# A change to a kernel

A Trainium2 kernel in raw Bass. Each change is traced through the code before it is run; then its result is given, and at the end why.

## The inputs

From the reference program:

~~~python
D_MODEL = 2048
BATCH = 1
SEQ = 256
DEPTH = 1
CHUNK = 64
N_META = 16
CONV_WIDTH = D_MODEL // 2
CONV_GROUPS = 8
CONV_KERNEL = 31
HEAD_DIM = 128
N_DELTA_HEADS = (D_MODEL // 2) // HEAD_DIM
DELTA_WIDTH = N_DELTA_HEADS * HEAD_DIM
SHORT_CONV = 4
MIX_WIDTH = CONV_WIDTH + DELTA_WIDTH
N_GROUPS = 4
EXPERTS_PER_GROUP = 8
N_EXPERTS = N_GROUPS * EXPERTS_PER_GROUP
TOP_K = 2
D_EXPERT = 512
EPS = 1e-6
IN_COLS = 2 * CONV_WIDTH + 4 * DELTA_WIDTH + 2 * N_DELTA_HEADS
kernel_name = 'hybrid_conformer_deltanet_hmoe'
_drawn_inputs = setup_inputs
def setup_inputs(seed: int = 0) -> dict:
    key = jax.random.key(seed)
    ks = jax.random.split(key, 24)
    f32 = jnp.float32
    def nrm(k, shape, scale):
        return jax.random.normal(k, shape, f32) * scale
    dt = jnp.exp(jax.random.uniform(ks[9], (DEPTH, N_DELTA_HEADS), f32, math.log(1e-3), math.log(1e-1)))
    return {
        'x': nrm(ks[0], (BATCH, SEQ, D_MODEL), 1.0),
        'meta': nrm(ks[1], (N_META, D_MODEL), 1.0),
        'attn_norm': 1.0 + nrm(ks[2], (DEPTH, D_MODEL), 0.02),
        'w_in': nrm(ks[3], (DEPTH, D_MODEL, IN_COLS), D_MODEL ** -0.5),
        'conv_dw_w': nrm(ks[4], (DEPTH, CONV_KERNEL, CONV_WIDTH), CONV_KERNEL ** -0.5),
        'conv_dw_b': nrm(ks[5], (DEPTH, CONV_WIDTH), 0.02),
        'conv_ln_g': 1.0 + nrm(ks[6], (DEPTH, CONV_WIDTH), 0.02),
        'conv_ln_b': nrm(ks[7], (DEPTH, CONV_WIDTH), 0.02),
        'short_conv_w': nrm(ks[8], (DEPTH, SHORT_CONV, 3 * DELTA_WIDTH), SHORT_CONV ** -0.5),
        'a_log': jnp.log(jax.random.uniform(ks[10], (DEPTH, N_DELTA_HEADS), f32, 1.0, 16.0)),
        'dt_bias': dt + jnp.log(-jnp.expm1(-dt)),
        'delta_norm_g': 1.0 + nrm(ks[11], (DEPTH, HEAD_DIM), 0.02),
        'w_out': nrm(ks[12], (DEPTH, MIX_WIDTH, D_MODEL), MIX_WIDTH ** -0.5),
        'ffn_norm': 1.0 + nrm(ks[13], (DEPTH, D_MODEL), 0.02),
        'w_group': nrm(ks[14], (DEPTH, D_MODEL, N_GROUPS), D_MODEL ** -0.5),
        'b_group': nrm(ks[15], (DEPTH, N_GROUPS), 0.01),
        'w_router': nrm(ks[16], (DEPTH, D_MODEL, N_EXPERTS), D_MODEL ** -0.5),
        'b_router': nrm(ks[17], (DEPTH, N_EXPERTS), 0.01),
        'w_gate': nrm(ks[18], (DEPTH, N_EXPERTS, D_MODEL, D_EXPERT), D_MODEL ** -0.5),
        'w_up': nrm(ks[19], (DEPTH, N_EXPERTS, D_MODEL, D_EXPERT), D_MODEL ** -0.5),
        'w_down': nrm(ks[20], (DEPTH, N_EXPERTS, D_EXPERT, D_MODEL), D_EXPERT ** -0.5),
        'final_norm': 1.0 + nrm(ks[21], (D_MODEL,), 0.02),
    }
def setup_inputs(seed=0):
    import zlib
    import numpy as np
    out = dict(_drawn_inputs(seed))
    spreads = {}
    factors = {'attn_norm': 3.403,
     'conv_ln_g': 12.531,
     'conv_ln_b': 24.536,
     'delta_norm_g': 3.714,
     'ffn_norm': 2.875,
     'b_group': 177.141,
     'b_router': 5.294,
     'final_norm': 21.144,
     'conv_dw_b': 3.368}
    for name, (base, spread) in spreads.items():
        noise = np.random.default_rng([zlib.crc32(name.encode()), seed]).standard_normal(out[name].shape)
        drawn = base * np.exp(spread * noise) if base else spread * noise
        out[name] = jnp.asarray(drawn.astype(out[name].dtype))
    for name, factor in factors.items():
        out[name] = (out[name] * factor).astype(out[name].dtype)
    return out
~~~

## The kernel

This version passes the check below. Parts that the changes do not touch are left out, as marked.

~~~python
from contextlib import ExitStack
import concourse.bass as bass
import numpy as np
from concourse import mybir
F32 = mybir.dt.float32
I32 = mybir.dt.int32
U32 = mybir.dt.uint32
ALU = mybir.AluOpType
ACT = mybir.ActivationFunctionType
AX = mybir.AxisListType.X
P = 128
D = 2048
KD = D // P
META = 16
SEQ = 256
TT = SEQ // P
T = META + SEQ
HD = 128
NH = 8
CW = 1024
TAPS = 31
SHORT = 4
# ... lines 23 to 29 left out
EPS = 1e-6
# ... lines 31 to 35 left out
PAIRS = NE // 2
AS_FREED = 16
# ... lines 38 to 46 stand in the diff
    cst = np.zeros((P, C_END), np.float32)
    cst[:, C_ID:C_ID + P] = i == j
# ... lines 49 to 51 left out
    cst[:, C_ONE:C_ONE + P] = 1
    cst[:, C_I64:C_I64 + CAP] = np.arange(CAP)
# ... lines 54 to 59 stand in the diff
    return cst, masks.reshape(P, -1)
def n_levels(c):
    return 4 if c == 0 else 7
# ... lines 63 to 83 left out
JOIN = len(LEVELS) - 1
PE_AT, ACT_AT, DVE_AT, POOL_AT = (delta_counts(e) for e in ("pe", "act", "dve", "pool"))
# ... lines 86 to 104 left out
TILES = tile_order()
LAST_C = [max(n for n, tl in enumerate(TILES) if tl[0] == "c" and tl[1] % 8 // 4 == hh) for hh in range(2)]
LAST_V = [max(n for n, tl in enumerate(TILES) if tl[0] == "c" and tl[1] // 4 == 4 + hh) for hh in range(2)]
C_ORDER = [tl[1] for tl in TILES if tl[0] == "c"]
# ... lines 109 to 119 left out
    for c, hh in GROUPS:
        q = max(q, 4 * ((LAST_C[hh] + 1) if c else (LAST_V[hh] + 2)) + 2)
        for event in delta_events("pe", c):
# ... lines 123 to 142 left out
def hybrid_kernel(nc, x, meta, attn_norm, w_in, conv_dw_w, conv_dw_b, conv_ln_g, conv_ln_b, short_conv_w,
                  a_log, dt_bias, delta_norm_g, w_out, ffn_norm, w_group, b_group, w_router, b_router,
                  w_gate, w_up, w_down, final_norm, cst_in, masks_in, out):
    with ExitStack() as ctx:
# ... lines 147 to 154 left out
        region_s = sb("region_s", 1536)
        region_m = sb("region_m", 4096 + 4 * T + BANK)
        cst = sb("cst", C_END)
# ... lines 158 to 166 left out
        small = sb("small", 416)
        rounds_i = sb("rounds_i", 2, I32)
        idx_u = sb("idx_u", 32, U32)
        banks = [ctx.enter_context(nc.psum_tensor(f"bank{i}", [P, BANK], F32))[:, :] for i in range(8)]
        slot = [ring[:, SLOT * s:SLOT * (s + 1)] for s in range(SLOTS)]
        region_q, region_y = region_qy[:, 0:QKV * (T + 3)], region_qy[:, QKV * (T + 3):]
        gate_e, conv_acc = region_m[:, 4096:4096 + 2 * T], region_m[:, 4096 + 2 * T:4096 + 4 * T]
# ... lines 174 to 176 left out
        ident, upper, lower = cst[:, C_ID:C_ID + P], cst[:, C_UP:C_UP + P], cst[:, C_LOW:C_LOW + P]
        supper, ones = cst[:, C_SUP:C_SUP + P], cst[:, C_ONE:C_ONE + P]
        mask3 = masks[:, :].rearrange("p (l n) -> p l n", n=P)
        g_attn, g_ffn, g_delta = cols[:, 0:16], cols[:, 16:32], cols[:, 32:33]
# ... lines 181 to 186 left out
        raw = region_q.rearrange("p (c t) -> p c t", t=T + 3)
        glu = region_y.rearrange("p (c t) -> p c t", t=HISTORY + T)
        mixT = region_m[:, 0:4096].rearrange("p (c t) -> p c t", t=SEQ)
        def temp(n, base=region_h):
            return base[:, BANK * n:BANK * (n + 1)].rearrange("p (h n) -> p h n", h=4)
        k_tok, r_tok, scratch, decay, att, ug, x_inv, y_inv = (temp(n) for n in range(8))
        rhs_part = rows[:, :].rearrange("p (h n) -> p h n", h=4)
        state = region_s[:, 0:1024].rearrange("p (h n) -> p h n", h=8)
        lmask = [temp(2, region_s), lmask1.rearrange("p (h n) -> p h n", h=4)]
        w_tok = lmask[1]
        o_tok = ug
        h_res = region_h[:, :].rearrange("p (t n) -> p t n", t=TT)
        un = region_u[:, 0:4096].rearrange("p (t n) -> p t n", t=TT)
        uTf = [region_s[:, BANK * i:BANK * (i + 1)].rearrange("p (k t) -> p k t", k=4) for i in range(2)]
# ... lines 201 to 209 stand in the diff
        ypair = region_m[:, 2816:4864]
        hs = region_s[:, 0:FE // 2]
# ... lines 212 to 222 left out
        ba_tok = small[:, 8:56].rearrange("p (c n) -> p c n", c=3)
        beta = small[:, 56:80].rearrange("p (c n) -> p c n", c=3)
        gdec = small[:, 80:104].rearrange("p (c n) -> p c n", c=3)
# ... lines 226 to 228 left out
        egs = small[:, 160:232].rearrange("p (c n) -> p c n", c=3)
        kk, rk, qq, rq = (small[:, 232 + 4 * i:236 + 4 * i] for i in range(4))
        coef_s, coef_a, coef_b, coef_o = (small[:, 248 + 4 * i:252 + 4 * i] for i in range(4))
        oo, ro, rq2, lnt = (small[:, 264 + 4 * i:268 + 4 * i] for i in range(4))
        lnq = small[:, 280:284]
# ... lines 234 to 295 left out
        ba_copied = sem("ba_copied")
        ba_turned = sem("ba_turned")
        gate_act = sem("gate_act")
        gate_dve = sem("gate_dve")
        gsum_done = sem("gsum_done")
        gexp_ready = sem("gexp_ready")
# ... lines 302 to 308 left out
        delta_pe = sem("delta_pe")
        delta_act = sem("delta_act")
        delta_dve = sem("delta_dve")
        delta_pool = sem("delta_pool")
# ... lines 313 to 358 left out
            def then(self, ins):
                ins.then_inc(self.s, 1)
                self.n += 1
                return ins
            def settle(self):
                self.eng.wait_ge(self.s, self.base + self.n)
        def b4(ap, n=P):
            return ap.unsqueeze(2).to_broadcast([ap.shape[0], 4, n])
        def m4(ap):
            return ap.unsqueeze(1).to_broadcast([ap.shape[0], 4, ap.shape[1]])
        bk = [b_[:, :].rearrange("p (h n) -> p h n", h=4) for b_ in banks]
# ... lines 370 to 541 left out
        def _(pe):
# ... lines 543 to 574 left out
            def gate_products():
                pe.wait_ge(later_loaded, 16 * N_LATER)
                pe.wait_ge(zeroed, 4)
                for k in range(KD):
                    side = 32 * (k % 4)
                    last = mm(banks[4][side:side + 32, 0:T], w_ba[:, 16 * k:16 * k + 32], uT[:, k, :],
                              start=k < 4, stop=k >= KD - 4)
# ... lines 582 to 593 stand in the diff
                    last = mm(banks[6][:, o + 16:o + 24], ones[0:m, :], gdec[0:m, c, :], start=True, stop=True)
                last.then_inc(gsum_done, 1)
            def project(n, b, j, width):
                if n >= 2:
                    pe.wait_ge((tile_read0, tile_read1)[n % 2], n // 2)
                for g in range(4):
# ... lines 600 to 611 left out
                        last.then_inc(tile_done, 1)
# ... lines 613 to 620 stand in the diff
                    t0, m = CHUNKS[c]
                    heads = [(j, 4 * hh + j) for j in range(4)]
                    pe.wait_ge(silu_done, QKV // 2 * hh + (12 if c else 8))
                    q_, k_, v_ = (lambda h, o=o: raw[:, o + h, SHORT - 1 + t0:SHORT - 1 + t0 + m] for o in (0, 8, 16))
# ... lines 625 to 635 stand in the diff
                    pe.wait_ge(delta_dve, DVE_AT[(g, "turn")])
# ... lines 637 to 666 stand in the diff
                                for b_, lo in zip(A_BANKS, HALVES):
                                    last = mm(bk[b_][lo, j, lo], lmask[v % 2][lo, j, lo], y_inv[lo, j, lo],
                                              start=True, stop=True)
                        last.then_inc(delta_pe, 1)
                        yield
                        pe.wait_ge(delta_act, ACT_AT[(g, f"a{v}")])
# ... lines 673 to 684 stand in the diff
                                for b_, lo in zip(Y_BANKS, HALVES):
# ... lines 686 to 688 left out
                        last.then_inc(delta_pe, 1)
                        yield
                    pe.wait_ge(delta_dve, DVE_AT[(g, f"b{n_levels(c) - 1}")])
                    for j, h in heads:
                        last = mm(bk[7][0:m, j, :], y_inv[0:m, j, 0:m], r_tok[0:m, j, :], start=True, stop=True)
# ... lines 694 to 713 stand in the diff
                for quarter, _ in enumerate(project(n, b, j, SEQ if kind == "z" else T - unused(kind, ch))):
# ... lines 715 to 989 left out
        def _(act):
# ... lines 991 to 998 left out
            def ln_exp_table():
                use_table("natural_log_exp_and_others")
# ... lines 1001 to 1026 left out
            for i in UT_BY_ACT:
                t, g = i // 4, i % 4
                act.wait_ge(x_turned, 2 + i)
                for k in range(4):
                    last = act_fn(uT[:, 4 * g + k, META + P * t:META + P * (t + 1)], bk[2 + i % 5][:, k, :], ACT.Copy,
                                  scale=g_attn[:, 4 * g + k:4 * g + k + 1])
                last.then_inc(ut_act, 1)
            def take_raw(n, i):
# ... lines 1035 to 1037 left out
                skip = unused("c", C_ORDER[i])
                act_fn(raw[:, C_ORDER[i], SHORT - 1 + skip:], banks[n % 2][:, 0:T - skip], ACT.Copy).then_inc(
# ... lines 1040 to 1047 stand in the diff
                act.wait_ge(gate_dve, 2)
                act_fn(tb[:, :, :], ta[:, :, :], ACT.Exp, scale=-1.0).then_inc(gate_act, 1)
                act_fn(beta[:, :, :], ba_tok[:, :, 0:NH], ACT.Exp, scale=-1.0).then_inc(gate_act, 1)
                act.wait_ge(later_loaded, 16 * N_LATER)
                act_fn(ea, alog_b[:, :], ACT.Exp).then_inc(gate_act, 1)
                act.wait_ge(gate_act, 1)
                act_fn(ta[:, :, :], tb[:, :, :], ACT.Ln, bias=1.0).then_inc(gate_act, 1)
# ... lines 1055 to 1097 stand in the diff
                                last = act_fn(scratch[lo, :, lo], bk[b_][lo, :, lo], ACT.Copy)
                        last.then_inc(delta_act, 1)
                        yield
                        yield
# ... lines 1102 to 1116 stand in the diff
                if m >= 2:
                    act.wait_ge(gated, m - 1)
# ... lines 1119 to 1249 left out
        def _(dve):
            tt, ts, stt = dve.tensor_tensor, dve.tensor_scalar, dve.scalar_tensor_tensor
            own = Order(dve, order_dve)
            def step(ins):
                own.then(ins)
                own.settle()
# ... lines 1256 to 1291 left out
                dve.wait_ge(cols_ready, 2)
            def gates():
# ... lines 1294 to 1300 stand in the diff
                dve.wait_ge(gate_dve, 1)
                stt(out=ta[:, :, :], in0=tb[:, :, :], scalar=-1.0, in1=tb[:, :, :], op0=ALU.mult, op1=ALU.max)
                ts(gdec[:, :, :], tb[:, :, :], 0.0, None, ALU.max).then_inc(gate_dve, 1)
                dve.wait_ge(gate_act, 4)
                tt(gdec[:, :, :], gdec[:, :, :], ta[:, :, :], ALU.add).then_inc(gate_dve, 1)
                dve.wait_ge(gate_dve, 3)
                stt(out=gdec[:, :, :], in0=gdec[:, :, :], scalar=-1.0, in1=ea.unsqueeze(1).to_broadcast([P, 3, NH]),
                    op0=ALU.mult, op1=ALU.mult).then_inc(gate_dve, 1)
# ... lines 1309 to 1314 stand in the diff
                acc = conv_acc[:, T * (i % 2) + t0:T * (i % 2 + 1)]
# ... lines 1316 to 1319 left out
                for j in range(1, SHORT):
                    ins = stt(out=acc, in0=raw[:, ch, j + t0:j + T], scalar=short_w[:, j, ch:ch + 1], in1=acc,
                              op0=ALU.mult, op1=ALU.add)
                    if j < SHORT - 1:
# ... lines 1324 to 1374 stand in the diff
                                tt(x_inv[lo, :, lo], x_inv[lo, :, lo], bk[b_][lo, :, lo], ALU.subtract)
                            for b_, lo in zip(Y_BANKS, HALVES):
                                last = tt(y_inv[lo, :, lo], y_inv[lo, :, lo], bk[b_][lo, :, lo], ALU.subtract)
                        last.then_inc(delta_dve, 1)
# ... lines 1379 to 1398 stand in the diff
                        if n_z:
                            last = stt(out=z4[:, 0:n_z], in0=bk[3][:, 0:n_z], scalar=g_delta, in1=z4[:, 0:n_z],
                                       op0=ALU.mult, op1=ALU.mult)
                        if n_z < 4:
                            last = ts(z4[:, n_z:], bk[3][:, n_z:], g_delta, None, ALU.mult)
                        last.then_inc(delta_dve, 1)
                        back_done.add(g)
                        yield
                    else:
                        dve.tensor_copy(state[:, hs4], bk[6]).then_inc(delta_dve, 1)
                        yield
            def conv():
                for j0 in range(0, 8, 2):
                    for tap in range(TAPS):
                        for j in (j0, j0 + 1):
# ... lines 1414 to 1417 left out
                            stt(out=acc, in0=glu[:, j, tap:tap + SEQ], scalar=dw_w[:, tap, j:j + 1],
                                in1=acc if tap else cols[:, 33 + j:34 + j].to_broadcast([P, SEQ]),
                                op0=ALU.mult, op1=ALU.add).then_inc(conv_tap, 1)
                yield 8
            n_gated = n_silu_z = 0
            back_done = set()
# ... lines 1424 to 1456 left out
            for n, (kind, j, _, _) in enumerate(TILES):
# ... lines 1458 to 1463 left out
                        some_taps(0 if event == "decay" else TAPS_BETWEEN if event else 2 * TAPS_BETWEEN)
# ... lines 1465 to 1469 left out
                elif kind in "az":
                    gate(n, kind, j, m_gate)
# ... lines 1472 to 1478 stand in the diff
                some_taps(TAPS_BETWEEN)
            some_taps(TAPS * 8)
            for i in range(4):
                pr = mixT[:, 2 * i:2 * i + 2, :]
                dve.wait_ge(ln_pe, i + 1)
                stt(out=pr, in0=banks[4 + i][:, :].rearrange("p (c n) -> p c n", c=2), scalar=-1.0 / P, in1=pr,
                    op0=ALU.mult, op1=ALU.add).then_inc(ln_dve, 1)
# ... lines 1486 to 1673 left out
        def _(pool):
            pool.memset(region_h[:, 0:P + BANK], 0.0).then_inc(warm_zeroed, 1)
            pool.memset(glu[:, :, 0:HISTORY], 0.0).then_inc(zeroed, 1)
            pool.memset(ba_tok[:, :, :], 0.0).then_inc(zeroed, 1)
# ... lines 1678 to 1680 left out
            pool.memset(raw[:, :, 0:SHORT - 1], 0.0).then_inc(zeroed, 1)
            def delta():
                for g in GROUPS:
                    c, hh = g
# ... lines 1685 to 1691 stand in the diff
                            pool.wait_ge(delta_dve, DVE_AT[(g, "att")])
                            args = (att[0:m], att[0:m], m4(upper[0:m, 0:m]))
                        elif event == "fade":
                            args = (state[:, hs4], state[:, hs4], b4(egs[:, c, 16 + 4 * hh:20 + 4 * hh]))
                        else:
                            v = int(event[4:])
                            if v == 0:
                                pool.wait_ge(delta_dve, DVE_AT[(g, "decay")])
                            elif v == 2:
                                pool.wait_ge(delta_dve, DVE_AT[(g, "lvl0")])
# ... lines 1702 to 1715 stand in the diff
            first_added = pool.value_load(rounds_i[0:1, 1:2], min_val=8 * PAIRS - 7, max_val=8 * PAIRS * (SEQ // CAP) - 7)
# ... lines 1717 to 1724 left out
def kernel(**inputs):
# ... lines 1726 to 1730 left out
    arrays, args = {}, []
    named = [(n, _np.ascontiguousarray(inputs[n])) for n in _INS]
    named += list(zip(("cst_in", "masks_in"), shape_constants()))
    for name, a in named:
        arrays[f"in_{name}_dram"] = a
        args.append(nc.dram_tensor(f"in_{name}_dram", a.shape, _mybir.dt.from_np(a.dtype), kind="ExternalInput").ap())
    args.append(nc.dram_tensor("out_0_dram", (1, SEQ, D), F32, kind="ExternalOutput").ap())
# ... lines 1738 to 1740 left out
~~~

## The check

Each version is built for the chip and then run in the instruction-level simulator with its race detector on. The run must end, and the outputs must be finite and agree with the reference within bounds. A version can fail by a data race, a semaphore race, a deadlock, NaN or inf, wrong values, a read of memory that it has not written, or a refusal by the build. The simulator fills memory that was never written with NaN and refuses most reads of bytes that still belong to an earlier tile. The race detector takes semaphore waits and drains, with what follows from them, as order. Queue order serves between TensorE's matmuls and transposes, except in the row-tile case below; on another engine it does not order a compute instruction's write after an earlier compute instruction's read, whatever the distance. It also counts as data races, when nothing orders them, two engines on one PSUM bank and 32-partition quadrant, reads included; two matmuls from different row tiles of one tiling mode into one bank and quadrant; and two Pool instructions in which different Q7 cores both read or both write the same 16 partitions, the cores being counted from each operand's start partition. A wait on an engine's compute instruction covers its earlier compute instructions. Most reads of SBUF or PSUM bytes last written under another tensor's name are refused, padding included.

## Change 1, to the kernel above

~~~diff
--- before.py
+++ after.py
@@ -38,9 +38,11 @@
 HISTORY = TAPS - 1 - META
 C_ID, C_UP, C_LOW, C_SUP, C_ONE, C_I64, C_I32, C_FOLD = 0, 128, 256, 384, 512, 640, 704, 736
 C_FOLD4 = 736 + 36
-C_END = C_FOLD4 + 16
+C_HEAD = C_FOLD4 + 16
+C_END = C_HEAD + 4
 LEVELS = [1, 2, 4, 8, 16, 32, 64]
 CHUNKS = [(0, META), (META, P), (META + P, P)]
+PK = 4 * META
 GROUPS = [(c, hh) for hh in range(2) for c in range(3)]
 def shape_constants():
     i, j = np.arange(P)[:, None], np.arange(P)[None, :]
@@ -54,6 +56,7 @@
     cst[:, C_I32:C_I32 + NE] = np.arange(NE)
     cst[:, C_FOLD:C_FOLD + 36] = i % CAP == np.arange(36)
     cst[:, C_FOLD4:C_FOLD4 + 16] = i % 32 == np.arange(16)
+    cst[:, C_HEAD:C_HEAD + 4] = i // META == np.arange(4)
     masks = np.zeros((P, len(LEVELS), P), np.float32)
     for n, b in enumerate(LEVELS):
         masks[:, n] = (i // (2 * b) == j // (2 * b)) & (i // b % 2 == 1) & (j // b % 2 == 0)
@@ -201,9 +204,14 @@
         w_slots = slot + [region_q[:, SLOT * i:SLOT * (i + 1)] for i in range(3)] + [region_y[:, 0:SLOT]]
         uTe = region_m[:, 768:2816].rearrange("p (k n) -> p k n", n=P)
         baT = region_s[:, 0:T]
+        kv0 = region_s[:, 512:512 + 2 * PK]
         lgT = rows[:, 0:SEQ]
         fold = cst[:, C_FOLD:C_FOLD + 36]
         fold4 = cst[:, C_FOLD4:C_FOLD4 + 16]
+        of_head = cst[0:PK, C_HEAD:C_HEAD + 4]
+        baT0 = region_s[:, T:T + PK]
+        g_pk, beta_pk = small[0:PK, 400:402], small[0:PK, 402:404]
+        head_part = small[0:PK, 404:412].rearrange("p (s j) -> p s j", s=2)
         logits_tok = [banks[2][:, SEQ + 36 * t:SEQ + 36 * (t + 1)] for t in range(TT)]
         ranks = banks[3][:, 0:3 * NE]
         ln_sq = [region_u[:, 2 * SEQ * i:2 * SEQ * (i + 1)].rearrange("p (c n) -> p c n", c=2) for i in range(4)]
@@ -582,12 +590,15 @@
                 last.then_inc(ba_done, 1)
             def gate_turns():
                 pe.wait_ge(ba_copied, 1)
-                for c, (t0, m) in enumerate(CHUNKS):
+                mm(banks[5][0:PK, 0:16], baT0, fold4, start=True, stop=True)
+                for c, (t0, m) in list(enumerate(CHUNKS))[1:]:
                     last = mm(banks[5][0:m, 16 * c:16 * (c + 1)], baT[:, t0:t0 + m], fold4, start=True, stop=True)
                 last.then_inc(ba_turned, 1)
             def decay_sums():
-                pe.wait_ge(gate_dve, 6)
-                for c, (t0, m) in enumerate(CHUNKS):
+                pe.wait_ge(gate_dve, 8)
+                for v in range(4):
+                    mm(banks[6][0:PK, 0:2], mask3[0:PK, v, 0:PK], g_pk, start=v == 0, stop=v == 3)
+                for c, (t0, m) in list(enumerate(CHUNKS))[1:]:
                     o = 24 * c
                     mm(banks[6][0:m, o:o + 8], upper[0:m, 0:m], gdec[0:m, c, :], start=True, stop=True)
                     mm(banks[6][0:m, o + 8:o + 16], lower[0:m, 0:m], gdec[0:m, c, :], start=True, stop=True)
@@ -613,8 +624,43 @@
                     elif j == 3:
                         last.then_inc(slot_free[s], 1)
                     yield
+            def delta_packed(g):
+                rows4 = slice(0, PK)
+                k4, v4 = kv0[:, 0:PK], kv0[:, PK:2 * PK]
+                tr(banks[2][rows4, 0:P], k4, ident)
+                tr(banks[3][rows4, 0:P], v4, ident)
+                mm(banks[5][rows4, 0:PK], k4, k4, start=True, stop=True).then_inc(delta_pe, 1)
+                yield
+                pe.wait_ge(delta_dve, DVE_AT[(g, "turn")])
+                pe.wait_ge(delta_act, ACT_AT[(g, "turn")])
+                mm(banks[6][rows4, 0:PK], ug[rows4, 0, 0:PK], lower[rows4, 0:PK], start=True, stop=True).then_inc(delta_pe, 1)
+                yield
+                pe.wait_ge(delta_pool, POOL_AT[(g, "mask0")])
+                tr(banks[3][rows4, 0:PK], lmask[0][rows4, 0, 0:PK], ident[rows4, 0:PK]).then_inc(delta_pe, 1)
+                yield
+                for v in range(1, n_levels(0)):
+                    pe.wait_ge(delta_pool, POOL_AT[(g, f"mask{v}")])
+                    pe.wait_ge(delta_dve, DVE_AT[(g, "lvl0" if v == 1 else f"b{v - 1}")])
+                    mm(banks[3][rows4, 0:PK], lmask[v % 2][rows4, 0, 0:PK], y_inv[rows4, 0, 0:PK],
+                       start=True, stop=True).then_inc(delta_pe, 1)
+                    yield
+                    pe.wait_ge(delta_act, ACT_AT[(g, f"a{v}")])
+                    if v == 1:
+                        pe.wait_ge(delta_dve, DVE_AT[(g, "rhs")])
+                    last = mm(banks[4][rows4, 0:PK], x_inv[rows4, 0, 0:PK], scratch[rows4, 0, 0:PK], start=True, stop=True)
+                    if v < n_levels(0) - 1:
+                        last = mm(banks[6][rows4, 0:PK], scratch[rows4, 0, 0:PK], x_inv[rows4, 0, 0:PK], start=True, stop=True)
+                    last.then_inc(delta_pe, 1)
+                    yield
+                pe.wait_ge(delta_dve, DVE_AT[(g, f"b{n_levels(0) - 1}")])
+                mm(banks[7][rows4, 0:P], y_inv[rows4, 0, 0:PK], r_tok[rows4, 0, :], start=True, stop=True).then_inc(delta_pe, 1)
+                yield
+                pe.wait_ge(delta_act, ACT_AT[(g, "solve")])
+                pe.wait_ge(delta_pool, POOL_AT[(g, "keys")])
+                mm(banks[6], k_tok[rows4, 0, :], w_tok[rows4], start=True, stop=True).then_inc(delta_pe, 1)
+                yield
             def delta():
-                pe.wait_ge(gexp_ready, 9)
+                pe.wait_ge(gexp_ready, 7)
                 prev = None
                 for g in GROUPS:
                     c, hh = g
@@ -625,11 +671,15 @@
                     if prev:
                         pe.wait_ge(delta_dve, DVE_AT[(prev, delta_events("dve", prev[0])[-1])])
                         pe.wait_ge(delta_act, ACT_AT[(prev, delta_events("act", prev[0])[-1])])
+                    if c == 0:
+                        for _ in delta_packed(g):
+                            yield
+                        prev = g
+                        continue
                     for j, h in heads:
                         tr(bk[2][0:m, j, :], k_(h), ident)
                         tr(bk[3][0:m, j, :], v_(h), ident)
-                        if c:
-                            tr(bk[4][0:m, j, :], q_(h), ident)
+                        tr(bk[4][0:m, j, :], q_(h), ident)
                         last = mm(bk[5][0:m, j, 0:m], k_(h), k_(h), start=True, stop=True)
                     last.then_inc(delta_pe, 1)
                     yield
@@ -637,30 +687,25 @@
                     pe.wait_ge(delta_act, ACT_AT[(g, "turn")])
                     for j, h in heads:
                         last = mm(bk[6][0:m, j, 0:m], ug[0:m, j, 0:m], lower[0:m, 0:m], start=True, stop=True)
-                    if c:
-                        mm(banks[7][0:m, :], lower[0:m, 0:m], ug[0:m, :, 0:m], start=True, stop=True)
-                        for j, h in heads:
-                            last = mm(bk[2][0:m, j, 0:m], k_(h), q_(h), start=True, stop=True)
+                    mm(banks[7][0:m, :], lower[0:m, 0:m], ug[0:m, :, 0:m], start=True, stop=True)
+                    for j, h in heads:
+                        last = mm(bk[2][0:m, j, 0:m], k_(h), q_(h), start=True, stop=True)
                     last.then_inc(delta_pe, 1)
                     yield
                     pe.wait_ge(delta_pool, POOL_AT[(g, "mask0")])
                     for j, h in heads:
                         last = tr(bk[3][0:m, j, 0:m], lmask[0][0:m, j, 0:m], ident[0:m, 0:m])
-                    if c:
-                        pe.wait_ge(delta_dve, DVE_AT[(g, "att")])
-                        for j, h in heads:
-                            mm(bk[5][:, j, :], k_(h), state[:, h, :], start=True, stop=True)
-                            last = mm(bk[2][:, j, :], q_(h), state[:, h, :], start=True, stop=True)
+                    pe.wait_ge(delta_dve, DVE_AT[(g, "att")])
+                    for j, h in heads:
+                        mm(bk[5][:, j, :], k_(h), state[:, h, :], start=True, stop=True)
+                        last = mm(bk[2][:, j, :], q_(h), state[:, h, :], start=True, stop=True)
                     last.then_inc(delta_pe, 1)
                     yield
                     for v in range(1, n_levels(c)):
                         pe.wait_ge(delta_pool, POOL_AT[(g, f"mask{v}")])
                         pe.wait_ge(delta_dve, DVE_AT[(g, "lvl0" if v == 1 else f"b{v - 1}")])
                         for j, h in heads:
-                            if c == 0:
-                                last = mm(bk[3][0:m, j, 0:m], lmask[v % 2][0:m, j, 0:m], y_inv[0:m, j, 0:m],
-                                          start=True, stop=True)
-                            elif v == JOIN:
+                            if v == JOIN:
                                 last = mm(bk[3][0:CAP, j, CAP:P], lmask[v % 2][CAP:P, j, 0:CAP], y_inv[CAP:P, j, CAP:P],
                                           start=True, stop=True)
                             else:
@@ -673,12 +718,7 @@
                         if v == 1:
                             pe.wait_ge(delta_dve, DVE_AT[(g, "rhs")])
                         for j, h in heads:
-                            if c == 0:
-                                last = mm(bk[4][0:m, j, 0:m], x_inv[0:m, j, 0:m], scratch[0:m, j, 0:m], start=True, stop=True)
-                                if v < n_levels(c) - 1:
-                                    last = mm(bk[6][0:m, j, 0:m], scratch[0:m, j, 0:m], x_inv[0:m, j, 0:m],
-                                              start=True, stop=True)
-                            elif v == JOIN:
+                            if v == JOIN:
                                 last = mm(bk[4][0:CAP, j, CAP:P], x_inv[0:CAP, j, 0:CAP], scratch[0:CAP, j, CAP:P],
                                           start=True, stop=True)
                             else:
@@ -694,20 +734,18 @@
                     last.then_inc(delta_pe, 1)
                     yield
                     pe.wait_ge(delta_act, ACT_AT[(g, "solve")])
-                    pe.wait_ge(delta_pool, POOL_AT[(g, "scores" if c else "keys")])
+                    pe.wait_ge(delta_pool, POOL_AT[(g, "scores")])
                     for j, h in heads:
                         if c < 2:
                             last = mm(bk[6][:, j, :], k_tok[0:m, j, :], w_tok[0:m, j, :], start=True, stop=True)
-                        if c:
-                            last = mm(bk[4][:, j, :], att[0:m, j, 0:m], w_tok[0:m, j, :], start=True, stop=True)
+                        last = mm(bk[4][:, j, :], att[0:m, j, 0:m], w_tok[0:m, j, :], start=True, stop=True)
                     last.then_inc(delta_pe, 1)
                     yield
-                    if c:
-                        pe.wait_ge(delta_dve, DVE_AT[(g, "scale")])
-                        for j, h in heads:
-                            last = tr(bk[3][:, j, :], o_tok[:, j, :], ident)
-                        last.then_inc(delta_pe, 1)
-                        yield
+                    pe.wait_ge(delta_dve, DVE_AT[(g, "scale")])
+                    for j, h in heads:
+                        last = tr(bk[3][:, j, :], o_tok[:, j, :], ident)
+                    last.then_inc(delta_pe, 1)
+                    yield
                     prev = g
             steps = delta()
             for n, (kind, ch, b, j) in enumerate(TILES):
@@ -1040,8 +1078,13 @@
                     (tile_read0, tile_read1)[n % 2], 1)
             def silu_raw(i):
                 act.wait_ge(short_done, i + 1)
-                t0 = META if C_ORDER[i] < NH else 0
-                act_fn(raw[:, C_ORDER[i], SHORT - 1 + t0:], conv_acc[:, T * (i % 2) + t0:T * (i % 2 + 1)], ACT.Silu
+                ch = C_ORDER[i]
+                if ch >= NH:
+                    if ch % NH >= 4:
+                        act.wait_ge(delta_pe, PE_AT[((0, 0), "turn")])
+                    to = PK * (ch // NH - 1) + META * (ch % 4)
+                    act_fn(kv0[:, to:to + META], conv_acc[:, T * (i % 2):T * (i % 2) + META], ACT.Silu)
+                act_fn(raw[:, ch, SHORT - 1 + META:], conv_acc[:, T * (i % 2) + META:T * (i % 2 + 1)], ACT.Silu
                        ).then_inc(silu_done, 1)
             def gate_logits():
                 ln_exp_table()
@@ -1055,43 +1098,68 @@
             def decays():
                 ln_exp_table()
                 act.wait_ge(gsum_done, 1)
-                for c, (_, m) in enumerate(CHUNKS):
+                act_fn(egs[0:PK, 0, 0:2], banks[6][0:PK, 0:2], ACT.Exp).then_inc(gexp_ready, 1)
+                for c, (_, m) in list(enumerate(CHUNKS))[1:]:
                     for at, n_ in ((0, m), (8, m), (16, P)):
                         act_fn(egs[0:n_, c, at:at + 8], banks[6][0:n_, 24 * c + at:24 * c + at + 8], ACT.Exp
                                ).then_inc(gexp_ready, 1)
+            def delta_packed(g):
+                rows4 = slice(0, PK)
+                act.wait_ge(delta_pe, PE_AT[(g, "turn")])
+                act_fn(k_tok[rows4, 0, :], banks[2][rows4, 0:P], ACT.Copy)
+                act_fn(r_tok[rows4, 0, :], banks[3][rows4, 0:P], ACT.Copy)
+                act_fn(scratch[rows4, 0, :], banks[2][rows4, 0:P], ACT.Square).then_inc(delta_act, 1)
+                yield
+                ln_exp_table()
+                act.wait_ge(delta_dve, DVE_AT[(g, "turn")])
+                own.then(act_fn(lnt[rows4, 0:1], kk[rows4, 0:1], ACT.Ln, bias=EPS))
+                own.settle()
+                own.then(act_fn(rk[rows4, 0:1], lnt[rows4, 0:1], ACT.Exp, scale=-0.5))
+                act.wait_ge(delta_pe, PE_AT[(g, "decay")])
+                act_fn(decay[rows4, 0, 0:PK], banks[6][rows4, 0:PK], ACT.Exp).then_inc(delta_act, 1)
+                yield
+                yield
+                for v in range(1, n_levels(0)):
+                    act.wait_ge(delta_pe, PE_AT[(g, f"a{v}")])
+                    act_fn(scratch[rows4, 0, 0:PK], banks[3][rows4, 0:PK], ACT.Copy).then_inc(delta_act, 1)
+                    yield
+                    yield
+                act.wait_ge(delta_pe, PE_AT[(g, "solve")])
+                for j in range(4):
+                    last = act_fn(w_tok[rows4, j, :], banks[7][rows4, 0:P], ACT.Copy, scale=of_head[:, j:j + 1])
+                last.then_inc(delta_act, 1)
+                yield
+                yield
             def delta():
                 for g in GROUPS:
                     c, hh = g
                     t0, m = CHUNKS[c]
+                    if c == 0:
+                        for _ in delta_packed(g):
+                            yield
+                        continue
                     act.wait_ge(delta_pe, PE_AT[(g, "turn")])
                     act_fn(k_tok[0:m], bk[2][0:m], ACT.Copy)
                     act_fn(r_tok[0:m], bk[3][0:m], ACT.Copy)
-                    last = act_fn(scratch[0:m], bk[2][0:m], ACT.Square)
-                    if c:
-                        last = act_fn(x_inv[0:m], bk[4][0:m], ACT.Square)
-                    last.then_inc(delta_act, 1)
+                    act_fn(scratch[0:m], bk[2][0:m], ACT.Square)
+                    act_fn(x_inv[0:m], bk[4][0:m], ACT.Square).then_inc(delta_act, 1)
                     yield
                     ln_exp_table()
                     act.wait_ge(delta_dve, DVE_AT[(g, "turn")])
                     own.then(act_fn(lnt[0:m], kk[0:m], ACT.Ln, bias=EPS))
-                    if c:
-                        own.then(act_fn(lnq[0:m], qq[0:m], ACT.Ln, bias=EPS))
+                    own.then(act_fn(lnq[0:m], qq[0:m], ACT.Ln, bias=EPS))
                     own.settle()
                     own.then(act_fn(rk[0:m], lnt[0:m], ACT.Exp, scale=-0.5))
-                    if c:
-                        own.then(act_fn(rq[0:m], lnq[0:m], ACT.Exp, scale=-0.5))
-                        own.then(act_fn(rq2[0:m], lnq[0:m], ACT.Exp, scale=-1.0))
+                    own.then(act_fn(rq[0:m], lnq[0:m], ACT.Exp, scale=-0.5))
+                    own.then(act_fn(rq2[0:m], lnq[0:m], ACT.Exp, scale=-1.0))
                     act.wait_ge(delta_pe, PE_AT[(g, "decay")])
                     act_fn(decay[0:m, :, 0:m], bk[6][0:m, :, 0:m], ACT.Exp).then_inc(delta_act, 1)
-                    if c:
-                        act_fn(att[0:m, :, 0:m], bk[7][0:m, :, 0:m], ACT.Exp).then_inc(delta_act, 1)
+                    act_fn(att[0:m, :, 0:m], bk[7][0:m, :, 0:m], ACT.Exp).then_inc(delta_act, 1)
                     yield
                     yield
                     for v in range(1, n_levels(c)):
                         act.wait_ge(delta_pe, PE_AT[(g, f"a{v}")])
-                        if c == 0:
-                            last = act_fn(scratch[0:m, :, 0:m], bk[3][0:m, :, 0:m], ACT.Copy)
-                        elif v == JOIN:
+                        if v == JOIN:
                             last = act_fn(scratch[0:CAP, :, CAP:P], bk[3][0:CAP, :, CAP:P], ACT.Copy)
                         else:
                             for b_, lo in zip(A_BANKS, HALVES):
@@ -1102,15 +1170,13 @@
                     act.wait_ge(delta_pe, PE_AT[(g, "solve")])
                     act_fn(w_tok[0:m], bk[7][0:m], ACT.Copy).then_inc(delta_act, 1)
                     yield
-                    if c:
-                        ln_exp_table()
-                        act.wait_ge(delta_dve, DVE_AT[(g, "apply")])
-                        own.then(act_fn(lnt[0:m], oo[0:m], ACT.Ln, bias=EPS))
-                        own.settle()
-                        act_fn(ro[0:m], lnt[0:m], ACT.Exp, scale=-0.5).then_inc(delta_act, 1)
-                    yield
-                    if c:
-                        yield
+                    ln_exp_table()
+                    act.wait_ge(delta_dve, DVE_AT[(g, "apply")])
+                    own.then(act_fn(lnt[0:m], oo[0:m], ACT.Ln, bias=EPS))
+                    own.settle()
+                    act_fn(ro[0:m], lnt[0:m], ACT.Exp, scale=-0.5).then_inc(delta_act, 1)
+                    yield
+                    yield
             def gate(n, kind, m):
                 use_table("silu_and_others" if kind == "z" else "sigmoid_and_others")
                 act.wait_ge(tile_done, n + 1)
@@ -1294,7 +1360,7 @@
                 dve.wait_ge(ba_turned, 1)
                 dve.wait_ge(zeroed, 5)
                 dve.wait_ge(later_loaded, 16 * N_LATER)
-                dve.tensor_copy(ba_tok[0:META, 0, :], banks[5][0:META, 0:16])
+                dve.tensor_copy(ba_tok[0:PK, 0, :], banks[5][0:PK, 0:16])
                 step(dve.tensor_copy(ba_tok[:, 1:3, :], banks[5][:, 16:48].rearrange("p (c n) -> p c n", c=2)))
                 dtb3 = dt_b[:, :].unsqueeze(1).to_broadcast([P, 3, NH])
                 tt(tb[:, :, :], ba_tok[:, :, NH:], dtb3, ALU.add).then_inc(gate_dve, 1)
@@ -1309,6 +1375,12 @@
                 ts(beta[:, :, :], beta[:, :, :], 1.0, None, ALU.add).then_inc(gate_dve, 1)
                 dve.wait_ge(gate_dve, 5)
                 dve.reciprocal(beta[:, :, :], beta[:, :, :]).then_inc(gate_dve, 1)
+                dve.wait_ge(gate_dve, 6)
+                for n, (one, all_) in enumerate(((g_pk, gdec), (beta_pk, beta))):
+                    step(tt(head_part, all_[0:PK, 0, :].rearrange("p (s j) -> p s j", s=2),
+                            of_head.unsqueeze(1).to_broadcast([PK, 2, 4]), ALU.mult))
+                    dve.tensor_reduce(one, head_part, AX, ALU.add).then_inc(gate_dve, 1)
+                    dve.wait_ge(gate_dve, 7 + n)
             def short_conv(n, i):
                 ch = C_ORDER[i]
                 t0 = META if ch < NH else 0
@@ -1324,51 +1396,75 @@
                         step(ins)
                     else:
                         ins.then_inc(short_done, 1)
+            def delta_packed(g):
+                hh, rows4 = g[1], slice(0, PK)
+                dve.wait_ge(delta_pe, PE_AT[(g, "turn")])
+                ts(ug[rows4, 0, 0:PK], upper[rows4, 0:PK], g_pk[:, hh:hh + 1], None, ALU.mult)
+                dve.wait_ge(delta_act, ACT_AT[(g, "turn")])
+                dve.tensor_reduce(kk[rows4, 0:1], scratch[rows4, 0, :], AX, ALU.add).then_inc(delta_dve, 1)
+                yield
+                dve.wait_ge(delta_act, ACT_AT[(g, "decay")])
+                own.then(tt(decay[rows4, 0, 0:PK], decay[rows4, 0, 0:PK], banks[5][rows4, 0:PK], ALU.mult))
+                step(tt(coef_b[rows4, 0:1], beta_pk[:, hh:hh + 1], rk[rows4, 0:1], ALU.mult))
+                step(tt(coef_s[rows4, 0:1], coef_b[rows4, 0:1], rk[rows4, 0:1], ALU.mult))
+                ts(decay[rows4, 0, 0:PK], decay[rows4, 0, 0:PK], coef_s[rows4, 0:1], None, ALU.mult).then_inc(delta_dve, 1)
+                yield
+                dve.wait_ge(delta_pe, PE_AT[(g, "lvl0")])
+                tt(y_inv[rows4, 0, 0:PK], ident[rows4, 0:PK], banks[3][rows4, 0:PK], ALU.subtract)
+                tt(x_inv[rows4, 0, 0:PK], ident[rows4, 0:PK], lmask[0][rows4, 0, 0:PK], ALU.subtract).then_inc(delta_dve, 1)
+                yield
+                ts(r_tok[rows4, 0, :], r_tok[rows4, 0, :], coef_b[rows4, 0:1], None, ALU.mult).then_inc(delta_dve, 1)
+                for v in range(1, n_levels(0)):
+                    yield
+                    dve.wait_ge(delta_pe, PE_AT[(g, f"b{v}")])
+                    if v < n_levels(0) - 1:
+                        tt(x_inv[rows4, 0, 0:PK], x_inv[rows4, 0, 0:PK], banks[6][rows4, 0:PK], ALU.subtract)
+                    tt(y_inv[rows4, 0, 0:PK], y_inv[rows4, 0, 0:PK], banks[4][rows4, 0:PK], ALU.subtract).then_inc(delta_dve, 1)
+                    yield
+                yield
+                dve.wait_ge(delta_pe, PE_AT[(g, "apply")])
+                dve.tensor_copy(state[:, 4 * hh:4 * hh + 4], bk[6]).then_inc(delta_dve, 1)
+                yield
             def delta():
-                dve.wait_ge(gexp_ready, 9)
+                dve.wait_ge(gexp_ready, 7)
                 for g in GROUPS:
                     c, hh = g
                     t0, m = CHUNKS[c]
                     hs4 = slice(4 * hh, 4 * hh + 4)
+                    if c == 0:
+                        for _ in delta_packed(g):
+                            yield
+                        continue
                     e_up = egs[0:m, c, hs4]
                     dve.wait_ge(delta_pe, PE_AT[(g, "turn")])
                     tt(ug[0:m, :, 0:m], m4(upper[0:m, 0:m]), b4(gdec[0:m, c, hs4], m), ALU.mult)
                     dve.wait_ge(delta_act, ACT_AT[(g, "turn")])
-                    last = dve.tensor_reduce(kk[0:m], scratch[0:m], AX, ALU.add)
-                    if c:
-                        last = dve.tensor_reduce(qq[0:m], x_inv[0:m], AX, ALU.add)
-                    last.then_inc(delta_dve, 1)
+                    dve.tensor_reduce(kk[0:m], scratch[0:m], AX, ALU.add)
+                    dve.tensor_reduce(qq[0:m], x_inv[0:m], AX, ALU.add).then_inc(delta_dve, 1)
                     yield
                     dve.wait_ge(delta_act, ACT_AT[(g, "decay")])
                     own.then(tt(decay[0:m, :, 0:m], decay[0:m, :, 0:m], bk[5][0:m, :, 0:m], ALU.mult))
                     own.then(tt(coef_b[0:m], beta[0:m, c, hs4], rk[0:m], ALU.mult))
-                    if c:
-                        tt(coef_a[0:m], e_up, rk[0:m], ALU.mult)
+                    tt(coef_a[0:m], e_up, rk[0:m], ALU.mult)
                     own.settle()
                     step(tt(coef_s[0:m], coef_b[0:m], rk[0:m], ALU.mult))
                     tt(decay[0:m, :, 0:m], decay[0:m, :, 0:m], b4(coef_s[0:m], m), ALU.mult).then_inc(delta_dve, 1)
-                    if c:
-                        dve.wait_ge(delta_act, ACT_AT[(g, "att")])
-                        tt(att[0:m, :, 0:m], att[0:m, :, 0:m], bk[2][0:m, :, 0:m], ALU.mult).then_inc(delta_dve, 1)
+                    dve.wait_ge(delta_act, ACT_AT[(g, "att")])
+                    tt(att[0:m, :, 0:m], att[0:m, :, 0:m], bk[2][0:m, :, 0:m], ALU.mult).then_inc(delta_dve, 1)
                     yield
                     dve.wait_ge(delta_pe, PE_AT[(g, "lvl0")])
                     tt(y_inv[0:m, :, 0:m], m4(ident[0:m, 0:m]), bk[3][0:m, :, 0:m], ALU.subtract)
                     tt(x_inv[0:m, :, 0:m], m4(ident[0:m, 0:m]), lmask[0][0:m, :, 0:m], ALU.subtract).then_inc(delta_dve, 1)
                     yield
-                    if c:
-                        step(tt(rhs_part[0:m], bk[5][0:m], b4(coef_a[0:m]), ALU.mult))
-                        own.then(tt(r_tok[0:m], r_tok[0:m], rhs_part[0:m], ALU.subtract))
-                        tt(o_tok[0:m], bk[2][0:m], b4(e_up), ALU.mult)
-                        own.settle()
+                    step(tt(rhs_part[0:m], bk[5][0:m], b4(coef_a[0:m]), ALU.mult))
+                    own.then(tt(r_tok[0:m], r_tok[0:m], rhs_part[0:m], ALU.subtract))
+                    tt(o_tok[0:m], bk[2][0:m], b4(e_up), ALU.mult)
+                    own.settle()
                     tt(r_tok[0:m], r_tok[0:m], b4(coef_b[0:m]), ALU.mult).then_inc(delta_dve, 1)
                     for v in range(1, n_levels(c)):
                         yield
                         dve.wait_ge(delta_pe, PE_AT[(g, f"b{v}")])
-                        if c == 0:
-                            if v < n_levels(c) - 1:
-                                tt(x_inv[0:m, :, 0:m], x_inv[0:m, :, 0:m], bk[6][0:m, :, 0:m], ALU.subtract)
-                            last = tt(y_inv[0:m, :, 0:m], y_inv[0:m, :, 0:m], bk[4][0:m, :, 0:m], ALU.subtract)
-                        elif v == JOIN:
+                        if v == JOIN:
                             last = tt(y_inv[0:CAP, :, CAP:P], y_inv[0:CAP, :, CAP:P], bk[4][0:CAP, :, CAP:P], ALU.subtract)
                         else:
                             for b_, lo in zip(X_BANKS, HALVES[:1 if v == JOIN - 1 else 2]):
@@ -1379,20 +1475,12 @@
                         yield
                     yield
                     dve.wait_ge(delta_pe, PE_AT[(g, "apply")])
-                    if c:
-                        step(tt(o_tok, o_tok, bk[4], ALU.add))
-                        step(tt(scratch, o_tok, o_tok, ALU.mult))
-                        step(dve.tensor_reduce(oo, scratch, AX, ALU.add))
-                        ins = stt(out=oo, in0=oo, scalar=1.0 / HD ** 2, in1=rq2, op0=ALU.mult, op1=ALU.mult)
-                        if c == 2:
-                            ins.then_inc(delta_dve, 1)
-                        else:
-                            dve.wait_ge(delta_pool, POOL_AT[(g, "fade")])
-                            tt(state[:, hs4], state[:, hs4], bk[6], ALU.add).then_inc(delta_dve, 1)
-                        dve.wait_ge(delta_act, ACT_AT[(g, "norm")])
-                        step(stt(out=coef_o, in0=ro, scalar=HD ** -0.5, in1=rq, op0=ALU.mult, op1=ALU.mult))
-                        tt(o_tok, o_tok, b4(coef_o), ALU.mult).then_inc(delta_dve, 1)
-                        yield
+                    step(tt(o_tok, o_tok, bk[4], ALU.add))
+                    step(tt(scratch, o_tok, o_tok, ALU.mult))
+                    step(dve.tensor_reduce(oo, scratch, AX, ALU.add))
+                    ins = stt(out=oo, in0=oo, scalar=1.0 / HD ** 2, in1=rq2, op0=ALU.mult, op1=ALU.mult)
+                    if c == 2:
+                        ins.then_inc(delta_dve, 1)
                         dve.wait_ge(delta_pe, PE_AT[(g, "back")])
                         n_z = min(max(n_silu_z - 4 * hh, 0), 4)
                         z4 = mixT[:, 8 + 4 * hh:12 + 4 * hh, t0 - META:t0 - META + P]
@@ -1472,7 +1560,9 @@
                     m_gate += 1
                 if n == 10:
                     dve.wait_ge(ba_done, 1)
-                    dve.tensor_copy(baT, banks[4][:, 0:T]).then_inc(ba_copied, 1)
+                    dve.tensor_copy(baT, banks[4][:, 0:T])
+                    dve.tensor_copy(baT0.rearrange("p (j t) -> p j t", j=4),
+                                    banks[4][:, 0:META].unsqueeze(1).to_broadcast([P, 4, META])).then_inc(ba_copied, 1)
                 if n == 11:
                     gates()
             for _ in steps:
@@ -1685,7 +1775,10 @@
                     m = CHUNKS[c][1]
                     hs4 = slice(4 * hh, 4 * hh + 4)
                     for event in delta_events("pool", c):
-                        if event == "keys":
+                        if event == "keys" and c == 0:
+                            pool.wait_ge(delta_act, ACT_AT[(g, "turn")])
+                            args = (k_tok[0:PK, 0, :], k_tok[0:PK, 0, :], egs[0:PK, 0, hh:hh + 1].to_broadcast([PK, P]))
+                        elif event == "keys":
                             pool.wait_ge(delta_act, ACT_AT[(g, "turn")])
                             args = (k_tok[0:m], k_tok[0:m], b4(egs[0:m, c, 8 + 4 * hh:12 + 4 * hh]))
                         elif event == "scores":
@@ -1702,14 +1795,16 @@
                                 pool.wait_ge(delta_pe, PE_AT[(g, "lvl0")])
                             elif v > 2:
                                 pool.wait_ge(delta_pe, PE_AT[(g, f"a{v - 2}")])
-                            if v == JOIN:
+                            if c == 0:
+                                args = (lmask[v % 2][0:PK, 0, 0:PK], decay[0:PK, 0, 0:PK], mask3[0:PK, v, 0:PK])
+                            elif v == JOIN:
                                 args = (lmask[v % 2][0:m, :, 0:CAP], decay[0:m, :, 0:CAP], m4(mask3[0:m, v, 0:CAP]))
                             else:
                                 args = (lmask[v % 2][0:m, :, 0:m], decay[0:m, :, 0:m], m4(mask3[0:m, v, 0:m]))
                         pool.tensor_tensor(*args, ALU.mult).then_inc(delta_pool, 1)
                         yield
             pool.wait_ge(later_loaded, 16 * N_LATER)
-            pool.wait_ge(gexp_ready, 9)
+            pool.wait_ge(gexp_ready, 7)
             for _ in delta():
                 pass
             read_rounds(pool)
~~~

### Trace

1. Hunks in order.
- Constants: `C_HEAD`, `PK = 64`, `cst` gains four columns.
- Views: `kv0` = region_s[512:640], `baT0` = region_s[272:336], `g_pk`, `beta_pk`, `head_part` in small[400:412].
- PE gates: bank 5 and bank 6 products for chunk 0 packed to 64 partitions; `gate_dve` threshold 6 to 8.
- PE: new `delta_packed` (banks 2 to 7), `gexp_ready` 9 to 7; the ordinary path loses `if c`.
- ACT: `silu_raw` writes `kv0`; `decays` increments 1 + 6; new `delta_packed`; ordinary path without `if c`.
- DVE: `gates` copies PK rows and adds two head sums; new `delta_packed`; ordinary path rewritten, its tail included.
- DVE copy of `baT0`; Pool: packed `keys` and masks, `gexp_ready` 7.

2. Constants and sizes. `i // META == np.arange(4)` has i as a column, giving [128, 4]; for rows 0 to 63 it selects the head. small is 416 wide and the views end at 412. Growth in SBUF is 16 bytes per partition. What else uses small[400:412] is left out.

3. Do the region_s views collide? `baT` is 0:272, `baT0` 272:336, `kv0` 512:640. `state` for heads 0 to 3 is 0:512 and for heads 4 to 7 is 512:1024; `lmask[0]` is 1024:1536. `state[:, 0:4]` is written at the end of group (0,0), long after `gate_turns` read `baT` (DVE waited `ba_turned`). `kv0` overlaps heads 4 to 7 only; those are first written in group (0,1) after `delta_pe` "apply", which follows PE's reads of `kv0`. The refill for hh = 1 is held by `act.wait_ge(delta_pe, PE_AT[((0, 0), "turn")])`, whose increment sits on the last matmul reading `kv0`, after both transposes. Closed. The tile order that decides when ACT reaches that wait is left out.

4. Gate arithmetic and counts. `gate_dve` before: 6. The new loop adds 7 and 8, each reduction waited by `dve.wait_ge(gate_dve, 7 + n)`, so `head_part` is not overwritten early and `beta_pk` is complete. PE waits 8. The bank 6 product sums four masks, `start=v == 0`, so the flags open one group of four; levels 1, 2, 4, 8 together are the strict lower triangle inside each block of 16. Transposed on g that is the sum over later tokens of the same head, the factor for keys. Later `start=True` matmuls in that bank clear bits, not data, as the Trainium skill's PSUM page says, and that group is already finished. `gexp_ready`: 1 + 2·3 = 7, matching all three waits.

5. Packed group (0,0), events on DVE: turn, decay, lvl0, rhs, b1, b2, b3, state copy. That is eight increments, the same as the old c = 0 path: turn 1, decay 1, lvl0 1, rhs 1, three levels, one copy. PE: turn, decay, lvl0, then a1, b1, a2, b2, a3, b3, solve, apply. ACT: turn, decay, a1 to a3, solve. All match.

6. Packed data and banks. Cross-head entries of `decay` and of bank 5 are finite, and `mask3[0:PK, v, 0:PK]` with v ≤ 3 zeroes them. The apply product `mm(banks[6], k_tok[rows4, 0, :], w_tok[rows4])` has K = 64, N = 512: one bank. `w_tok` is spread by `of_head`, so each head's column block holds only its own 16 rows. Bank 3 is rewritten at lvl0 after PE waited `ACT_AT[(g, "turn")]`, at a1 after DVE lvl0, at a2 after ACT a1. Bank 4 waits "rhs", then the previous b. ACT overwrites `scratch` at a1 only after `DVE_AT` turn, when the `kk` reduction is done. Pool multiplies `k_tok` after ACT turn, and PE reads it after `POOL_AT` keys. The group closes.

7. Ordinary path on PE, now always c ≥ 1. The dropped conditions were true for c = 1 and 2, so the sequence is unchanged, including the tail:
`pe.wait_ge(delta_dve, DVE_AT[(g, "scale")])` followed by four transposes of `o_tok` and one increment of `delta_pe` ("back").
ACT likewise: waits "apply" from DVE, computes `ro`, increments "norm".

8. Ordinary path on DVE, the tail. Before, for c = 1 and 2: an increment at apply (on `ins` for c = 2, on the state addition for c = 1), then `dve.wait_ge(delta_act, ACT_AT[(g, "norm")])`, `coef_o`, and `tt(o_tok, o_tok, b4(coef_o), ALU.mult).then_inc(delta_dve, 1)`, then `yield`, then `dve.wait_ge(delta_pe, PE_AT[(g, "back")])`. All of the norm wait, the `coef_o` product, the `o_tok` scaling and the state addition are minus lines with no plus counterpart. Is the removal really in the file? The hunk header says 20 lines become 12: three context, six added, three context make 12. The next hunk's shift falls from +96 to +88, which agrees.

9. What the remaining text does. `if c == 2:` now owns the whole back block, and the old `else`, meant for c = 0, pairs with it. For c = 1 DVE therefore runs `dve.tensor_copy(state[:, hs4], bk[6]).then_inc(delta_dve, 1)`, one increment standing in the apply position, and yields. Nothing on DVE gives "scale" or the closing increment for that group.

10. Run group (1,0) to the end. Let A be the `delta_dve` count at its apply. DVE reaches A with the copy. ACT's wait for apply passes and it raises norm. PE finishes apply, then waits for `DVE_AT[(g, "scale")]`, the old event after apply, A + 1. DVE's next delta step is group (2,0): `dve.wait_ge(delta_pe, PE_AT[(g, "turn")])`, which PE issues only after its "back" of (1,0). PE waits for DVE at A + 1; DVE waits for PE's turn of (2,0). No other printed line increments `delta_dve`. Could the event table, which is left out, drop "scale" for c = 1? PE looks that key up for c = 1 and the passing code increments it after apply; the table is not in the diff. The cycle stands.

11. Would c = 2 escape alone? There DVE increments at apply and then waits for "back", while PE's "back" waits for "scale". It is the same cycle inside a single group, so the fault does not depend on c = 1.

12. A second consequence. For c = 1 the copy to `state` no longer waits `POOL_AT[(g, "fade")]`, although Pool's "fade" reads and writes the same `state[:, hs4]`. If fade precedes mask6 or scores on Pool, PE's waits on those cover it; if it comes last, the two are an unordered pair just before the stall. The event list is left out. The copy also drops the carried state, wrong values that would be seen only if the run ended.

13. Remaining places. The packed Pool operands are all SBUF with 64 partitions from 0; `baT0` is read from bank 4 after `ba_done` and its increment covers the `baT` copy before it. Nothing else found.

14. Ranking. The missing "scale" increment stalls PE and DVE in the first group with c = 1 on every schedule. The fade race is only possible, and the wrong state is never reached in an output. The forecast is a hang.

Verdict before the run: it deadlocks (chance of passing: 2 in 100).

### Result

The version deadlocked.

~~~text
DeadlockException: Deadlock detected!
simulate(): machine quiescent with 33 timeline(s) still parked — deadlock:
  core 0 I-132: parked on SemWait { wait: SyncWait { sync_type: semaphore, id: 112, ant_name: Some("slot_free0"), wait_mode: sem_ge_imm, wait_value: Some(3), wait_reg: None }, receive_overhead_ns: 0 }
  core 0 I-1368: parked on SemWait { wait: SyncWait { sync_type: semaphore, id: 180, ant_name: Some("delta_dve"), wait_mode: sem_ge_imm, wait_value: Some(21), wait_reg: None }, receive_overhead_ns: 29 }
  core 0 I-4970: parked on SemWait { wait: SyncWait { sync_type: semaphore, id: 178, ant_name: Some("delta_pe"), wait_mode: sem_ge_imm, wait_value: Some(30), wait_reg: None }, receive_overhead_ns: 8 }
[cut]
~~~

## Trying a fix

Steps 8 to 11 found it. PE is parked on `delta_dve` at 21: group (0,0) gives 8, (1,0) reaches 20 at apply, and "scale" is 21. A DVE wait for `delta_pe` 30 is turn of (2,0), beyond 28 at apply. The list is cut.

~~~diff
--- before.py
+++ after.py
@@ -1482,18 +1482,22 @@
                     if c == 2:
                         ins.then_inc(delta_dve, 1)
-                        dve.wait_ge(delta_pe, PE_AT[(g, "back")])
-                        n_z = min(max(n_silu_z - 4 * hh, 0), 4)
-                        z4 = mixT[:, 8 + 4 * hh:12 + 4 * hh, t0 - META:t0 - META + P]
-                        if n_z:
-                            last = stt(out=z4[:, 0:n_z], in0=bk[3][:, 0:n_z], scalar=g_delta, in1=z4[:, 0:n_z],
-                                       op0=ALU.mult, op1=ALU.mult)
-                        if n_z < 4:
-                            last = ts(z4[:, n_z:], bk[3][:, n_z:], g_delta, None, ALU.mult)
-                        last.then_inc(delta_dve, 1)
-                        back_done.add(g)
-                        yield
                     else:
-                        dve.tensor_copy(state[:, hs4], bk[6]).then_inc(delta_dve, 1)
-                        yield
+                        dve.wait_ge(delta_pool, POOL_AT[(g, "fade")])
+                        tt(state[:, hs4], state[:, hs4], bk[6], ALU.add).then_inc(delta_dve, 1)
+                    dve.wait_ge(delta_act, ACT_AT[(g, "norm")])
+                    step(stt(out=coef_o, in0=ro, scalar=HD ** -0.5, in1=rq, op0=ALU.mult, op1=ALU.mult))
+                    tt(o_tok, o_tok, b4(coef_o), ALU.mult).then_inc(delta_dve, 1)
+                    yield
+                    dve.wait_ge(delta_pe, PE_AT[(g, "back")])
+                    n_z = min(max(n_silu_z - 4 * hh, 0), 4)
+                    z4 = mixT[:, 8 + 4 * hh:12 + 4 * hh, t0 - META:t0 - META + P]
+                    if n_z:
+                        last = stt(out=z4[:, 0:n_z], in0=bk[3][:, 0:n_z], scalar=g_delta, in1=z4[:, 0:n_z],
+                                   op0=ALU.mult, op1=ALU.mult)
+                    if n_z < 4:
+                        last = ts(z4[:, n_z:], bk[3][:, n_z:], g_delta, None, ALU.mult)
+                    last.then_inc(delta_dve, 1)
+                    back_done.add(g)
+                    yield
             def conv():
                 for j0 in range(0, 8, 2):
~~~

Groups with c of 1 and 2 again raise apply, "scale" and the closing count, with the former yields, so PE can issue "back" and the next turn. The state addition waits for "fade" again. Packed groups keep their eight increments. The remaining risk is a fault hidden behind the stall, chiefly in group (0,1), or a left-out user of `small` or `region_s`; the printed waits and block arithmetic give no sign of one. Chance of passing: 88 in 100.

The patched version passed the check.

The pass confirms that restoring the tail cures the fault; the patched version was not run on a chip. It gives up nothing of the packed path and restores only waits the kernel had. The try's "A DVE wait for `delta_pe` 30" says more than the message, which names no engine: ACT's turn wait for (2,0) has that value too. The pass does not show whether the fade wait was needed by itself.

## Why change 1 failed

A wait for at least a count needs enough increments to reach it from work that does not itself wait, directly or through another engine, on what the waiter issues only after that wait; the page on debugging hangs in the Trainium skill lists unsatisfiable semaphore waits as a cause. Before the change, `if c:` held the whole tail, so both ordinary chunks raised "scale", and `else` served chunk 0 alone. The change deleted the norm wait, `coef_o` and the scaling that raised "scale" for both chunks, and left `else` to chunk 1. By the code no increment can come, so a chip would hang too.

The trace in hindsight. The forecast was right; steps 8 to 10 decided it. Step 10 is overbroad in "No other printed line increments `delta_dve`": the printed lines of later groups do, but all stand behind the turn wait, so the cycle holds. Its doubt about the event table is settled: the wait value shows that "scale" is still counted. Step 11's cycle for c = 2 was never reached. Step 12's copy stands before the stall, so the wrong state was written, but the run ended before any output was compared. The printed part of the message reports no race, and whether there is one rests on the left-out Pool event order. The patched version waits for fade and adds to the state for c = 1, and raises scale for c = 1 and c = 2. Step 3 left the tile order open; the pass shows no stall from it.

To carry over. When a conditional shared by several cases is flattened, check which case each surviving `if` and `else` now serves, and count each case's semaphore increments against the waits other engines still make.
